# A change to a kernel

A Trainium2 kernel in raw Bass. Each change is traced through the code before it is run; then its result is given, and at the end why.

## The inputs

From the reference program:

~~~python
D_MODEL = 1024
BATCH = 1
SEQ = 256
DEPTH = 2
DEC_BATCH = 8
DEC_SEQ = 4
PAST_LEN = 1024
PAGE_SIZE = 128
N_EVEN = (DEPTH + 1) // 2
N_ODD = DEPTH // 2
HD_A = 64
D_A = D_MODEL // 2
H_A = D_A // HD_A
MOBA_BLOCK = 256
MOBA_TOPK = 3
Q_CHUNK = 16
N_BUCKETS = 32
MAX_DISTANCE = 128
C_CONV = D_MODEL // 2
CONV_W = 31
D_IN_EVEN = 3 * D_A + 2 * C_CONV
D_MIX_EVEN = D_A + C_CONV
D_GM = D_MODEL
GM_CHUNK = 128
G_C = 8
CG = D_GM // G_C
N_MEM = 256
H_X = 4
HD_X = D_MODEL // H_X
N_EXPERTS = 16
N_GROUPS = 4
EPG = N_EXPERTS // N_GROUPS
TOP_K = 2
D_FF = 512
ALPHA = (2 * DEPTH) ** 0.25
BETA = (8 * DEPTH) ** -0.25
LN_EPS = 1e-5
kernel_name = 'hybrid_moba_conv_gmlp_moe_decoder_step'
~~~

The reference program's inputs, by name, type and shape:

~~~text
x_prompt: float32 [1, 256, 1024]
x_sample: float32 [8, 4, 1024]
cache_k: float32 [1, 80, 128, 8, 64]
cache_v: float32 [1, 80, 128, 8, 64]
state_conv: float32 [1, 8, 30, 512]
cache_mem_k: float32 [2, 8, 256, 4, 256]
cache_mem_v: float32 [2, 8, 256, 4, 256]
page_table: int32 [8, 8]
mem_prompt: float32 [1, 256, 1024]
rel_bias: float32 [32, 8]
w_in_even: float32 [1, 1024, 2560]
conv_w: float32 [1, 31, 512]
conv_b: float32 [1, 512]
conv_ln_g: float32 [1, 512]
conv_ln_b: float32 [1, 512]
w_out_even: float32 [1, 1024, 1024]
w_in_odd: float32 [1, 1024, 2048]
sgu_ln_g: float32 [1, 1024]
sgu_ln_b: float32 [1, 1024]
sgu_w: float32 [1, 8, 128, 128]
sgu_b: float32 [1, 8, 128]
w_out_odd: float32 [1, 1024, 1024]
w_xq: float32 [2, 1024, 1024]
w_xkv: float32 [2, 1024, 2048]
w_xo: float32 [2, 1024, 1024]
w_router: float32 [1024, 16]
router_bias: float32 [16]
w_exp_gate: float32 [2, 16, 1024, 512]
w_exp_up: float32 [2, 16, 1024, 512]
w_exp_down: float32 [2, 16, 512, 1024]
ln_g: float32 [2, 3, 1024]
ln_b: float32 [2, 3, 1024]
~~~

## The kernel

This version passes the check below. Parts that the changes do not touch are left out, as marked.

~~~python
from contextlib import ExitStack
import numpy as np
import concourse.bass as bass
from concourse import mybir
ALU = mybir.AluOpType
ACT = mybir.ActivationFunctionType
X = mybir.AxisListType.X
F32 = mybir.dt.float32
I32 = mybir.dt.int32
BF16 = mybir.dt.bfloat16
P = 128
D = 1024
SEQ = 256
DB, DS = 8, 4
NTOK = SEQ + DB * DS
S0 = SEQ
DEPTH = 2
PAST, PAGE = 1024, 128
NPAGE = PAST // PAGE
# ... lines 20 to 22 left out
NB_BUCKET, MAXDIST = 32, 128
NMEM, HX, HDX = 256, 4, 256
NE, NG, EPG, DFF = 16, 4, 4, 512
FT = D // P
ALPHA = (2 * DEPTH) ** 0.25
# ... lines 28 to 30 left out
SLOTS = 6
KSTEPS, XSTEPS = 16, 8
PROMPT_SCORES_AFTER, PROMPT_VALUES_AFTER, MEMORY_VALUES_AFTER = 1, 10, 5
# ... lines 34 to 45 stand in the diff
def bucket(n):
    n = np.maximum(n, 0)
    half = NB_BUCKET // 2
# ... lines 49 to 52 left out
def shape_constants():
    c = np.zeros((P, NCONST), np.float32)
    c[:, C_ID:C_ID + P] = np.eye(P)
    row = np.arange(P)
# ... lines 57 to 68 left out
    c[32:, C_ONCE + 32:C_ONCE + 48] = 0
    c[:, C_LIMIT:C_LIMIT + NFURTHER] = CAP * np.arange(1, NFURTHER + 1) + 0.5
    c[:, C_PLACE:C_PLACE + NE] = CAP * np.arange(NE)
# ... lines 72 to 77 stand in the diff
        t[32 * j + bucket(n)[n >= 0], T_OH4 + np.arange(380)[n >= 0]] = 1
        k = np.arange(PAST)
# ... lines 80 to 84 left out
def unit_order():
# ... lines 86 to 89 left out
    for l in range(DEPTH):
# ... lines 91 to 96 left out
        u += [("memK", l, g, h) for g in range(2) for h in range(2)]
        u += [("memV", l, g, t) for g in range(2) for t in range(2)]
# ... lines 99 to 105 stand in the diff
def tile_order():
    t = []
    def add(stage, n, owners):
        t.extend((stage, i, owners[i % len(owners)]) for i in range(n))
# ... lines 110 to 150 left out
    for l in range(DEPTH):
# ... lines 152 to 190 left out
        if l + 1 < DEPTH:
            t.append((f"mk{l + 1}", 0, "s"))
        add(f"router{l}", 1, "s")
        add(f"xtok{l}", 6, "s")
# ... lines 195 to 201 stand in the diff
    return t
# ... lines 203 to 205 left out
def build(nc, x_prompt, x_sample, cache_k, cache_v, state_conv, cache_mem_k, cache_mem_v, page_table,
# ... lines 207 to 212 left out
    UIDX = {u: i for i, u in enumerate(units)}
# ... lines 214 to 222 left out
    with ExitStack() as ctx:
        def sb(name, shape, dt=F32):
            return ctx.enter_context(nc.sbuf_tensor(name, shape, dt))
# ... lines 226 to 235 stand in the diff
        parT = sb("parT", [P, FT, 14])
        cparT = sb("cparT", [P, 4, 34])
        wrt = sb("wrt", [P, FT, NE])
# ... lines 239 to 244 left out
        psS = ctx.enter_context(nc.psum_tensor("psS", [P, 2, 512], F32))
        psN = ctx.enter_context(nc.psum_tensor("psN", [P, 512], F32))
        psV = ctx.enter_context(nc.psum_tensor("psV", [P, 512], F32))
        def view(off, *shape):
            n = int(np.prod(shape))
            v = arena[:, off:off + n]
            if len(shape) == 2:
                return v.rearrange("p (a b) -> p a b", b=shape[1])
# ... lines 253 to 260 stand in the diff
        prow = view(1536, 1024)
# ... lines 262 to 267 left out
        xtok = view(7168, 3, 1024)
# ... lines 269 to 273 left out
        kT = view(12472, 4, NTOK)
        vtok = view(13624, 3, 512)
        SBIAS = view(15160, 1024)
        OBIAS = view(16184, 2, 32)
        PTP = view(16248, 2, 384)
        NOUGHT = SBIAS
        RB4 = view(17016, 32)
        SBL = view(17048, 128)
        ucmp = std[:, 0:128].rearrange("p (f m) -> p f m", f=4)
        tab16 = rs[:, 0:190].bitcast(BF16)
# ... lines 284 to 295 left out
        XPT = view(10240, 2, 512)
# ... lines 297 to 306 stand in the diff
        PICK = view(11664, 3, NE)
        MORE = view(11712, NE)
        BASE = view(11728, NE)
        SCAN = view(11744, NE)
        ROW = view(11760, 2, 3)
        WT = view(11766, 2, 3)
        IDX = arena[:, 11772:11778].bitcast(I32).rearrange("p (a b) -> p a b", b=3)
# ... lines 314 to 316 left out
        STEPI, LASTI = arena[:, 11812:11844].bitcast(I32), arena[:, 11844:11845].bitcast(I32)
        STATS = view(11848, 3, 2, 6)
        MV = view(11884, 3, 2)
        VE, SD, RS, NM = (view(11890 + 3 * i, 3) for i in range(4))
        ones = view(11904, P)
# ... lines 322 to 332 stand in the diff
        vT = view(0, 8, NTOK)
# ... lines 334 to 338 left out
        rows_of = [P, P, DB * DS]
        def dram(name, *shape):
            return nc.dram_tensor(name, shape, F32, kind="Internal").ap()
        by_slot = dram("by_slot", NROW, D)
        unit_in = [sem(f"unit_in{i}") for i in range(SLOTS)]
        values_used = sem("values_used")
        acc_full = sem("acc_full")
# ... lines 346 to 363 left out
        scores_read = sem("scores_read")
# ... lines 365 to 383 left out
        mem_in = [sem(f"mem_in{l}") for l in range(DEPTH)]
        qx_ready = sem("qx_ready")
# ... lines 386 to 401 stand in the diff
        norm_ready = sem("token_norm_ready")
# ... lines 403 to 406 left out
        y_left = sem("y_left")
# ... lines 408 to 413 stand in the diff
                self.h = sem(f"{tag}_h")
                self.turned = sem(f"{tag}_h_turned")
                self.ht = sem(f"{tag}_ht")
                self.down = sem(f"{tag}_down")
# ... lines 418 to 425 stand in the diff
        out_even = sem("out_even")
        out_mem = sem("out_mem")
        out_rest = sem("out_rest")
# ... lines 429 to 431 left out
        def slot_rows(c):
            return bass.ds(nc.s_assert_within(CAP * c, 0, NROW - CAP,
                                              skip_runtime_bounds_check_because="there are at most NCHUNK chunks"), CAP)
        def ACC(stage, i):
            return acc[:, TIDX[stage, i] % NACC, :]
        def full(eng, stage, i):
            eng.wait_ge(acc_full, FILLED[TIDX[stage, i] + 1])
# ... lines 439 to 441 left out
        def bank_free(pe, stage, i):
            n = TIDX[stage, i] - NACC
            while n >= 0 and OWNER[n] == "-":
                n -= NACC
            if n >= 0:
                pe.wait_ge(*emptied_by(n))
        def evacuated(eng, stage, i):
            eng.wait_ge(*emptied_by(TIDX[stage, i]))
# ... lines 450 to 452 left out
        def owned(who, stage, n):
# ... lines 454 to 466 stand in the diff
            return 8 * turn_of(nth)
# ... lines 468 to 484 left out
        def slot_free(sp, u):
            if u < SLOTS:
# ... lines 487 to 493 stand in the diff
                full(sp, *READER[k])
        block = ctx.enter_context(nc.Block())
        @block.sync
        def _(sp):
            sp.dma_start(xtok[:, 0:2, :], x_prompt[0].rearrange("(t p) d -> p t d", p=P)).then_inc(in_x, 16)
            sp.dma_start(xtok[0:32, 2, :], x_sample.rearrange("b s d -> (b s) d")).then_inc(in_x, 16)
            sp.dma_start(pages[:, :], page_table.rearrange("(a b) n -> a (b n)", a=1)).then_inc(in_pages, 16)
            def mat(w, n):
                return w[:, 512 * n:512 * n + 512].rearrange("(k p) n -> p k n", p=P)
            def load(u, dst8):
                kind = units[u]
                s = unit_in[u % SLOTS]
                if kind[0] in "KV":
                    cache = cache_k if kind[0] == "K" else cache_v
                    _, g, c = kind
                    for b4 in range(4):
                        for t in range(2):
                            at = (4 * g + b4) * NPAGE + 2 * c + t
                            page = sp.value_load(pages[0:1, at:at + 1], min_val=0, max_val=NPHYS - 1)
                            sp.dma_start(dst8[:, 2 * b4 + t, :],
                                         cache[0, bass.ds(page, 1)].rearrange("a t h d -> (a t) (h d)")).then_inc(s, 16)
                    return
                if kind[0] == "memK":
                    _, l, g, h = kind
                    d4 = slot(u).rearrange("p (b t n) -> p b t n", b=4, t=2)
                    for b4 in range(4):
                        rows = cache_mem_k[l, 4 * g + b4].rearrange("(t p) h d -> p t (h d)", p=P)
                        sp.dma_start(d4[:, b4], rows[:, :, 512 * h:512 * h + 512]).then_inc(s, 16)
                    return
                if kind[0] == "memV":
                    _, l, g, t = kind
                    d4 = slot(u).rearrange("p (b n) -> p b n", b=4)
                    for b4 in range(4):
                        rows = cache_mem_v[l, 4 * g + b4].rearrange("(t p) h d -> p t (h d)", p=P)
                        sp.dma_start(d4[:, b4], rows[:, t, :]).then_inc(s, 16)
# ... lines 529 to 533 left out
                else:
                    _, l, n = kind
                    src = mat({"out": (w_out_even, w_out_odd)[l][0], "xkv": w_xkv[l], "xq": w_xq[l],
                               "xo": w_xo[l]}[kind[0]], n)
                sp.dma_start(dst8, src).then_inc(s, 16)
            u = 0
            while u < len(units):
                if units[u] == ("K", 0, 0):
                    sp.wait_ge(in_pages, 16)
                if u == UIDX["V", 0, 0] + SLOTS:
                    sp.wait_ge(kt_read, KSTEPS)
                    sp.dma_start(memtok[0], mem_prompt[0].rearrange("(t p) d -> p t d", p=P)).then_inc(mem_in[0], 16)
                if units[u][0] != "moe":
                    slot_free(sp, u)
                    load(u, slot(u).rearrange("p (k n) -> p k n", k=8))
# ... lines 549 to 578 stand in the diff
                return pe.matmul(out, lhsT, rhs, start=first, stop=last)
            def project(stage, u, rhs, j0, ready=None, cols=NTOK, order=tuple(range(8))):
                W = slot(u).rearrange("p (k n) -> p k n", k=8)
                arrived(pe, u)
                for j in range(4):
# ... lines 584 to 589 left out
                    last.then_inc(acc_full, 1)
            def mean_tile(stage, zz, w1, n, ready):
# ... lines 592 to 595 left out
                last.then_inc(acc_full, 1)
            pe.wait_ge(in_const, 16)
            pe.wait_ge(in_x, 32)
            for i in range(8):
# ... lines 600 to 603 left out
                last.then_inc(acc_full, 1)
# ... lines 605 to 609 left out
            W = slot(2).rearrange("p (k n) -> p k n", k=8)
# ... lines 611 to 806 left out
            def cross(l):
# ... lines 808 to 905 left out
                for i in range(4):
# ... lines 907 to 912 left out
                    last.then_inc(acc_full, 1)
                if l + 1 < DEPTH:
                    memory_turned(l + 1)
# ... lines 916 to 941 stand in the diff
                bank_free(pe, f"router{l}", 0)
                for t, r in enumerate(rows_of):
# ... lines 944 to 948 left out
                last.then_inc(acc_full, 1)
                for i in range(6):
                    t, half = i // 2, i % 2
# ... lines 952 to 955 left out
                    last.then_inc(acc_full, 1)
# ... lines 957 to 960 left out
                for t in (3, 0, 1, 2):
                    for s_ in range(min(t + 1, 3)):
                        last = mm(R[:, NE * t:NE * t + NE], cst[:, C_BEFORE:C_BEFORE + P] if s_ == t else ones,
                                  MASK[:, s_, :], s_ == 0, s_ == min(t, 2))
# ... lines 965 to 1020 stand in the diff
                        bank_free(pe, f"xf{l}", f)
                        for t, r in enumerate(rows_of):
# ... lines 1023 to 1025 left out
                        last.then_inc(acc_full, 1)
            for l in range(DEPTH):
                if l:
# ... lines 1029 to 1033 left out
                    mean_tile("vvar", mixT, ones_d[:, :], 8, lambda k: pe.wait_ge(sq_v, k // 2 + 1))
                    pe.wait_ge(w_masked, 1)
                    for i in range(2):
# ... lines 1037 to 1039 left out
                        last.then_inc(acc_full, 1)
# ... lines 1041 to 1045 left out
                    last.then_inc(acc_full, 1)
                    for i in range(6):
                        t, half = i // 2, i % 2
# ... lines 1049 to 1080 left out
        def evac(eng, who, stage, n, body):
            for i in owned(who, stage, n):
                full(eng, stage, i)
                body(i, ACC(stage, i)).then_inc(emptied[who], 1)
# ... lines 1085 to 1092 left out
        def common(eng, who):
            copy, scale = copier(eng, who), scaler(eng, who)
            def rows(i):
                return P if i < 2 else 32
            def xkt(l, i):
                for n in (4 * i + 1, 4 * i + 3):
                    if OWNER[TIDX[f"xkt{l}", n]] != who:
                        continue
                    full(eng, f"xkt{l}", n)
                    if l == 0 and i == 0:
                        eng.wait_ge(slots_zero, 16 * NXT)
                    if 8 * l + i >= 2:
                        eng.wait_ge(xk_read, 8 * l + max(i - 1, 0))
                    copy(MKT[l][i % 2][:, n % 4 - 1:n % 4 + 1, :], two_banks(f"xkt{l}", n)).then_inc(emptied[who], 1)
            def kt(i, between=lambda n: None):
                for n in (4 * i + 1, 4 * i + 3):
                    full(eng, "kt", n)
                    if i >= 2:
                        eng.wait_ge(kt_read, i - 1)
                    copy(KT[:, i % 2, n % 4 - 1:n % 4 + 1, :], two_banks("kt", n)).then_inc(emptied[who], 1)
                    between(n)
            def cnew_left(l):
                eng.wait_ge(out_rest, 16 * (5, 6)[l])
            return dict(
# ... lines 1117 to 1130 left out
                mk=lambda l: evac(eng, who, f"mk{l}", 4, lambda i, a: copy(
# ... lines 1132 to 1135 left out
                mktok=lambda l: cnew_left(l) or evac(eng, who, f"mktok{l}", 4, lambda i, a: copy(
                    mktok[l][:, i // 2, 512 * (i % 2):512 * (i % 2) + 512], a)),
                xq=lambda l: evac(eng, who, f"xq{l}", 8, lambda i, a: scale(qT[:, i, :], a[:, 0:NTOK], HDX ** -0.5)),
# ... lines 1139 to 1147 stand in the diff
        def sample_rows(eng, who, g):
            copy = copier(eng, who)
            full(eng, f"pvt{g}", 0)
# ... lines 1151 to 1157 left out
            ins.then_inc(emptied[who], 1)
        def ptpo(eng, who, table, l=None):
            copy = copier(eng, who)
# ... lines 1161 to 1180 left out
        def _(dve):
            steps = [0]
            def link(ins):
                steps[0] += 1
                ins.then_inc(dve_step, 1)
                dve.wait_ge(dve_step, steps[0])
# ... lines 1187 to 1338 left out
            for l in range(DEPTH):
# ... lines 1340 to 1401 left out
                def mem_rows(g):
                    dve.wait_ge(values_used, 8 + 4 * l + 2 * g + 2)
                    dve.tensor_copy(XPV[:, 1, :], psN[:, :]).then_inc(xpv_ready, 1)
# ... lines 1405 to 1424 left out
                if l + 1 < DEPTH:
                    cm["memT"](l + 1)
# ... lines 1427 to 1432 stand in the diff
                sc, sel, cmp_ = RT[:, 48:96], RT[:, 96:144], RT[:, 144:336]
# ... lines 1434 to 1473 left out
                dve.tensor_tensor(POS, R[:, 0:48].rearrange("p (t e) -> p t e", t=3),
                                  BASE.unsqueeze(1).to_broadcast([P, 3, NE]), ALU.add).then_inc(emptied["v"], 1)
                evacuated(dve, f"rank{l}", 0)
                link(dve.tensor_tensor(POS, POS, MASK, ALU.mult))
# ... lines 1478 to 1492 stand in the diff
                link(dve.reciprocal(mx, mx))
                link(dve.tensor_tensor(COMB, tmp.rearrange("p (t e) -> p t e", t=3),
                                       mx.unsqueeze(2).to_broadcast([P, 3, NE]), ALU.mult))
                for pick in range(2):
# ... lines 1497 to 1528 stand in the diff
                    dve.wait_ge(gathered[t], 32 * (l + 1))
                    link(dve.scalar_tensor_tensor(out=YA[0:r, t, :], in0=YA[0:r, t, :], scalar=WT[0:r, 0, t:t + 1],
                                                  in1=XTOK[0:r, t, :], op0=ALU.mult, op1=ALU.add))
# ... lines 1532 to 1563 left out
        def _(act):
# ... lines 1565 to 1657 left out
            for l in range(DEPTH):
# ... lines 1659 to 1697 left out
                def mem_rows(g):
                    act.wait_ge(values_used, 8 + 4 * l + 2 * g + 2)
                    act.activation(XPV[:, 0, :], psV[:, :], ACT.Copy).then_inc(xpv_ready, 1)
# ... lines 1701 to 1717 left out
                    .then_inc(emptied["s"], 1)
# ... lines 1719 to 1742 stand in the diff
                    act.wait_ge(var_ready, 3 * l + t + 1)
# ... lines 1744 to 1751 left out
                if l + 1 < DEPTH:
                    evac(act, "s", f"xf{l}", 8, lambda f, a: act.activation(
                        xT[:, f, :], a[:, 0:NTOK], ACT.Identity, bias=parT[:, f, 3 * l + 8:3 * l + 9],
                        scale=parT[:, f, 3 * l + 2:3 * l + 3]))
        @block.gpsimd
        def _(pool):
# ... lines 1758 to 1767 left out
            pool.dma_start(rbias[:, :], router_bias.rearrange("(a e) -> a e", a=1).to_broadcast([P, NE])).then_inc(in_misc, 16)
# ... lines 1769 to 1787 left out
            pool.dma_start(new_conv_prompt[0, 0], cnew[0:30, 0, :]).then_inc(out_rest, 16)
            pool.dma_start(new_conv_sample[0, :, 26:30, :], cnew[0:32, 1, :]).then_inc(out_rest, 16)
# ... lines 1790 to 1806 left out
            for l in range(DEPTH):
                if l:
                    evacuated(pool, "vtok", 4), evacuated(pool, "vtok", 5)
                    pool.dma_start(new_gmlp_v[0].rearrange("b s d -> (b s) d"), gvtok[0:32, 2, :]).then_inc(out_rest, 16)
                if l == 0:
                    last_channels()
                    pool.wait_ge(scores_read, 2)
                    pool.memset(NOUGHT, 0.0).then_inc(nought, 1)
                    pool.wait_ge(nought, 1)
                    for n in range(NXT):
                        r = min(P, NROW - P * n)
                        pool.dma_start(by_slot[P * n:P * n + r], NOUGHT[0:r]).then_inc(slots_zero, 16)
                    full(pool, "xpo0", 3)
                    pool.dma_start(memtok[1], mem_prompt[0].rearrange("(t p) d -> p t d", p=P)).then_inc(mem_in[1], 16)
                for i in range(4):
# ... lines 1822 to 1848 stand in the diff
                    for pick, to in ((0, YA), (1, YB)):
                        pool.indirect_dma_start(to[0:r, t, :], None, by_slot,
                                                bass.IndirectOffsetOnAxis(IDX[0:r, pick, t:t + 1], 0)).then_inc(gathered[t], 16)
                if l == 0:
# ... lines 1853 to 1860 left out
                    pool.tensor_copy(W4R, W4.unsqueeze(2).to_broadcast([DS, 8, DB, DS])).then_inc(w_masked, 1)
# ... lines 1862 to 1872 left out
            pool.dma_start(y_prompt[0].rearrange("(t p) d -> p t d", p=P), YA[:, 0:2, :]).then_inc(out_rest, 16)
            pool.dma_start(y_sample.rearrange("b s d -> (b s) d"), YA[0:32, 2, :]).then_inc(out_rest, 16)
# ... lines 1875 to 1884 left out
def kernel(**inputs):
# ... lines 1886 to 1892 left out
    for name in _INS + list(consts):
        a = _np.ascontiguousarray(inputs[name] if name in inputs else consts[name])
        arrays[f"in_{name}"] = a
        args.append(nc.dram_tensor(f"in_{name}", a.shape, _mybir.dt.from_np(a.dtype), kind="ExternalInput").ap())
    for i, shape in enumerate(_OUTS):
        args.append(nc.dram_tensor(f"out_{i}", shape, _mybir.dt.float32, kind="ExternalOutput").ap())
# ... lines 1899 to 1901 left out
~~~

## The check

Each version is built for the chip and then run in the instruction-level simulator with its race detector on. The run must end, and the outputs must be finite and agree with the reference within bounds. A version can fail by a data race, a semaphore race, a deadlock, NaN or inf, wrong values, a read of memory that it has not written, or a refusal by the build. The simulator fills memory that was never written with NaN and refuses most reads of bytes that still belong to an earlier tile.

## Change 1, to the kernel above

~~~diff
--- before.py
+++ after.py
@@ -34,12 +34,13 @@
 UNIT = 8 * 512
 NACC = 4
 C_ID, C_OWN, C_IDX, C_FIRST, C_TRI = 0, 128, 192, 196, 200
-C_BEFORE, C_ONCE, C_LIMIT, C_PLACE, C_BLOCK, C_REP = 216, 344, 392, 400, 416, 448
-NCONST = 480
+C_BEFORE, C_ONCE, C_LIMIT, C_PLACE, C_BLOCK, C_REP, C_ROW = 216, 344, 392, 400, 416, 448, 480
+NCONST = 512
 CAP = 32
 NCHUNK = NE + (2 * NTOK - NE) // CAP
 NROW = CAP * NCHUNK
 NXT = -(-NROW // P)
+SETS = 3
 NFURTHER = -(-NTOK // CAP) - 1
 T_OH4, T_OHS = 0, 380
 NTABLE = 380 + PAST + DB * DS
@@ -72,6 +73,7 @@
     r = np.arange(32)
     c[:32, C_BLOCK:C_BLOCK + 32] = (r[:, None] // 4 == r[None, :] // 4) & (r[:, None] <= r[None, :])
     c[:4, C_REP:C_REP + 32] = np.tile(np.eye(4), 8)
+    c[:, C_ROW:C_ROW + CAP] = np.arange(CAP)
     t = np.zeros((P, NTABLE), np.float32)
     for j in range(4):
         n = np.arange(380) - 252 + 128 - j
@@ -99,7 +101,7 @@
         u += [("xo", l, n) for n in range(2)]
         if l + 1 < DEPTH:
             u += [("xkv", l + 1, n) for n in range(2)]
-        u += [("moe", l, n) for n in range(3 * NE)]
+        u += [("moe", l, n) for n in range(SLOTS)]
         if l + 1 < DEPTH:
             u += [("xkv", l + 1, n) for n in range(2, 4)]
     return u
@@ -195,7 +197,6 @@
         add(f"rank{l}", 1, "v")
         if l + 1 < DEPTH:
             t += [(f"mk{l + 1}", n, "s") for n in (1, 2, 3)]
-        add(f"xg{l}", 2 * NXT, "vs")
         if l + 1 < DEPTH:
             add(f"mv{l + 1}", 4, "s")
             add(f"xf{l}", 8, "vs")
@@ -226,10 +227,8 @@
         def sem(name):
             return ctx.enter_context(nc.semaphore(name))
         ring = sb("ring", [P, SLOTS, UNIT])
-        xT = sb("xT", [P, FT, NTOK])
-        zT = sb("zT", [P, FT, NTOK])
-        mixT = sb("mixT", [P, FT, NTOK])
-        qT = sb("qT", [P, FT, NTOK])
+        feats = sb("feats", [P, 4 * FT * NTOK])
+        xT, zT, mixT, qT = (feats[:, FT * NTOK * i:FT * NTOK * (i + 1)].rearrange("p (f m) -> p f m", f=FT) for i in range(4))
         arena = sb("arena", [P, 17408])
         cst = sb("cst", [P, NCONST])
         ones_d = sb("ones_d", [P, P])
@@ -253,8 +252,6 @@
             if len(shape) == 3:
                 return v.rearrange("p (a b c) -> p a b c", b=shape[1], c=shape[2])
             return v
-        def flat(t, a, b):
-            return t.rearrange("p f m -> p (f m)")[:, 0:a * b].rearrange("p (a b) -> p a b", b=b)
         ident = cst[:, C_ID:C_ID + P]
         KT = view(0, 8, 512).rearrange("p (s b) m -> p s b m", s=2)
         tab = view(0, NTABLE)
@@ -297,10 +294,9 @@
         QX = [arena[:, a:a + 2048].rearrange("p (b f m) -> p b f m", f=8, m=32) for a in (11264, 4096)]
         MKT = [[view(13312, 4, 512), view(15360, 4, 512)], [view(2048, 4, 512), view(15104, 4, 512)]]
         memtok = [view(2048, 2, 1024), view(8448, 2, 1024)]
-        XE = view(0, FT, NROW)
+        EXTRA = [arena[:, 0:UNIT], arena[:, UNIT:2 * UNIT], feats[:, 2 * FT * NTOK:2 * FT * NTOK + UNIT]]
         YA, YB = view(0, 3, 1024), view(3072, 3, 1024)
         XTOK = view(8448, 3, 1024)
-        XROWS = [flat(b, 2, 1024) for b in (zT, mixT, qT)]
         POS = view(11520, 3, NE)
         COMB = view(11568, 3, NE)
         MASK = view(11616, 3, NE)
@@ -322,11 +318,14 @@
         OVER = view(12032, NE, NFURTHER)
         RT = arena[:, 12128:12128 + 672]
         work = zT.rearrange("p f m -> p (f m)")
-        XS = work[:, 0:256].rearrange("p (f m) -> p f m", m=CAP)
-        SG = work[:, 256:512]
-        H = work[:, 512:768]
-        HT = work[:, 768:896].rearrange("p (j m) -> p j m", j=2)
-        YS = work[0:CAP, 896:1920]
+        XS = work[:, 0:256].rearrange("p (j m) -> p j m", j=2)
+        XR = work[:, 256:512]
+        SG = work[:, 512:768]
+        H = work[:, 768:1024]
+        HT = work[:, 1024:1152].rearrange("p (j m) -> p j m", j=2)
+        YS = work[:, 1152:1664]
+        PT, EQA, EQB = (work[:, 1664 + 96 * i:1760 + 96 * i].rearrange("p (t m) -> p t m", m=CAP) for i in range(3))
+        LEFT = work[:, 1952:1958].rearrange("p (a b) -> p a b", b=3)
         W4 = arena[0:DS, 10496:10528].rearrange("p (g t) -> p g t", g=8)
         W4R = arena[0:DS, 10528:10784].rearrange("p (g b t) -> p g b t", g=8, b=DB)
         GAMMA, BETA = view(12800, 1024), view(13824, 1024)
@@ -386,16 +385,13 @@
         comb_ready = sem("comb_ready")
         ranks_ready = sem("ranks_ready")
         scores_set = sem("router_scores_set")
-        slots_ready = sem("slots_ready")
-        scattered = sem("scattered")
         nought = sem("nought_set")
         slots_zero = sem("slots_zero")
-        rows_in = [sem(f"rows_in{i}") for i in range(3)]
+        extra_in = [sem(f"extra_in{i}") for i in range(3)]
         ones_ready = sem("rank_ones_ready")
         steps_ready = sem("steps_ready")
         x_scaled = sem("x_scaled")
-        gate_up_used = sem("gate_up_used")
-        down_used = sem("down_used")
+        expert_used = sem("expert_used")
         gathered = [sem(f"gathered{t}") for t in range(3)]
         var_ready = sem("token_var_ready")
         sd_ready = sem("token_sd_ready")
@@ -408,6 +404,11 @@
         y_right = sem("y_right")
         class Chunks:
             def __init__(self, tag):
+                self.table = sem(f"{tag}_table")
+                self.compared = sem(f"{tag}_compared")
+                self.picked = sem(f"{tag}_picked")
+                self.rows_out = sem(f"{tag}_rows_out")
+                self.rows_turned = sem(f"{tag}_rows_turned")
                 self.rows = sem(f"{tag}_x_rows")
                 self.gate_up = sem(f"{tag}_gate_up")
                 self.silu = sem(f"{tag}_silu")
@@ -418,8 +419,6 @@
                 self.y = sem(f"{tag}_y")
                 self.stored = sem(f"{tag}_y_stored")
         chunks = [Chunks(f"chunk{l}") for l in range(DEPTH)]
-        def matrix_done(sp, j, n):
-            sp.wait_ge((gate_up_used, gate_up_used, down_used)[j], n)
         g_in = sem("gmlp_in")
         w_masked = sem("w_masked")
         mixed = sem("mixed")
@@ -454,13 +453,19 @@
             return [i for i in range(n) if OWNER[TIDX[stage, i]] == who]
         def slot(u):
             return ring[:, u % SLOTS, :]
-        LANDED = []
+        def experts_in(j):
+            return -(-(NE - j // 3) // SETS)
+        LANDED, BEFORE = [], []
         total = [0] * SLOTS
         for n, k in enumerate(units):
-            total[n % SLOTS] += 16 * (8 if k[0] in "KV" else 4 if k[0][:3] == "mem" else 1)
+            BEFORE.append(total[n % SLOTS])
+            total[n % SLOTS] += 16 * (8 if k[0] in "KV" else 4 if k[0][:3] == "mem" else experts_in(k[2]) if k[0] == "moe" else 1)
             LANDED.append(total[n % SLOTS])
-        def arrived(eng, u, more=0):
-            eng.wait_ge(unit_in[u % SLOTS], LANDED[u] + more)
+        def arrived(eng, u):
+            eng.wait_ge(unit_in[u % SLOTS], LANDED[u])
+        def place(l, p, j):
+            u = UIDX["moe", l, 3 * p + j] if p < 2 else None
+            return (slot(u), unit_in[u % SLOTS], BEFORE[u]) if p < 2 else (EXTRA[j], extra_in[j], 16 * experts_in(6) * l)
         def turn_of(nth):
             return 2 * (nth // 3) + nth % 3
         def xr(nth):
@@ -487,7 +492,8 @@
                 return
             k = units[u - SLOTS]
             if k[0] == "moe":
-                matrix_done(sp, k[2] % 3, NE * k[1] + k[2] // 3 + 1)
+                p = k[2] // 3
+                sp.wait_ge(expert_used, NE * k[1] + p + 1 + SETS * (experts_in(3 * p) - 1))
             elif k[0] in ("V", "memV"):
                 sp.wait_ge(values_used, 4 * k[1] + k[2] + 1 if k[0] == "V" else 8 + 4 * k[1] + 2 * k[2] + k[3] + 1)
             else:
@@ -549,30 +555,26 @@
                     u += 1
                     continue
                 l = units[u][1]
-                def expert_pair(i, first):
-                    for j in range(6):
-                        if first:
-                            slot_free(sp, u + j)
-                        else:
-                            matrix_done(sp, j % 3, NE * l + j // 3 - 1 + 2 * i)
-                        e = 2 * i + j // 3
-                        w = (w_exp_gate, w_exp_up, w_exp_down)[j % 3]
-                        k = 8 if j % 3 < 2 else 4
-                        sp.dma_start(slot(u + j).rearrange("p (k n) -> p k n", k=k),
-                                     w[l, bass.ds(e, 1)].rearrange("a (k p) n -> p (a k) n", p=P))\
-                          .then_inc(unit_in[(u + j) % SLOTS], 16)
-                expert_pair(0, True)
-                sp.wait_ge(scattered, 16 * 6 * (l + 1))
-                for n in range(3):
-                    sp.dma_start(XROWS[n], by_slot[256 * n:256 * n + 256].rearrange("(t p) d -> p t d", p=P))\
-                      .then_inc(rows_in[n], 16)
-                full(sp, f"xg{l}", 3)
-                sp.dma_start(XROWS[0], by_slot[768:1024].rearrange("(t p) d -> p t d", p=P)).then_inc(rows_in[0], 16)
-                full(sp, f"xg{l}", 5)
-                sp.dma_start(XROWS[1][0:NROW - 1024, 0, :], by_slot[1024:NROW]).then_inc(rows_in[1], 16)
-                with sp.Fori(1, NE // 2) as i:
-                    expert_pair(i, False)
-                u += 3 * NE
+                def expert(e, p, n):
+                    for j in range(3):
+                        where, landed, _ = place(l, p, j)
+                        w = (w_exp_gate, w_exp_up, w_exp_down)[j]
+                        sp.dma_start(where.rearrange("p (k n) -> p k n", k=(8, 8, 4)[j]),
+                                     w[l, bass.ds(e, 1)].rearrange("a (k p) n -> p (a k) n", p=P)).then_inc(landed, 16)
+                for p in range(2):
+                    for j in range(3):
+                        slot_free(sp, u + 3 * p + j)
+                    expert(p, p, 0)
+                full(sp, f"var{3 * l + 1}", 0)
+                sp.wait_ge(out_mem, 32 * (l + 1))
+                expert(2, 2, 0)
+                with sp.Fori(1, NE // SETS) as n:
+                    for p in range(SETS):
+                        sp.wait_ge(expert_used, NE * l + 1 + p + SETS * (n - 1))
+                        expert(SETS * n + p, p, n)
+                sp.wait_ge(expert_used, NE * l + NE - SETS)
+                expert(NE - 1, 0, NE // SETS)
+                u += SLOTS
         @block.tensor
         def _(pe):
             def mm(out, lhsT, rhs, first, last):
@@ -916,26 +918,37 @@
                 mean_tile(f"var{nth}", mixT, ones_d[:, :], 8, lambda k: pe.wait_ge(squared, 4 * turn_of(nth) + k // 2 + 1))
                 if l + 1 < DEPTH:
                     memory_keys(l + 1, (0,))
+            def pick(S, c):
+                pe.wait_ge(S.table, c + 1)
+                for t in range(3):
+                    for q in range(4):
+                        last = mm(psN[32 * q:32 * q + 32, 0:256], PT[:, t, :], XTOK[:, t, 256 * q:256 * q + 256], t == 0, t == 2)
+                last.then_inc(S.picked, 1)
+            def turn_picked(S, c):
+                pe.wait_ge(S.rows_out, c + 1)
+                for j in range(2):
+                    last = pe.transpose(psN[:, P * j:P * j + P], XR[:, P * j:P * j + P], ident)
+                last.then_inc(S.rows_turned, 1)
             def gate_and_up(S, c, Wg, Wu):
                 pe.wait_ge(S.rows, c + 1)
                 for k in range(8):
                     for q in range(4):
-                        last = mm(psS[32 * q:32 * q + 32, 0, 0:256], XS[:, k, :],
+                        last = mm(psS[32 * q:32 * q + 32, 0, 0:256], XS[:, k % 2, 32 * (k // 2):32 * (k // 2) + 32],
                                   (Wg, Wu)[q // 2][:, k, 256 * (q % 2):256 * (q % 2) + 256], k == 0, k == 7)
                 last.then_inc(S.gate_up, 1)
             def turn_h(S, c):
                 pe.wait_ge(S.h, c + 1)
+                pe.wait_ge(S.y, c + 1)
                 for j in range(2):
-                    last = pe.transpose(psN[:, P * j:P * j + P], H[:, P * j:P * j + P], ident)
+                    last = pe.transpose(psV[:, P * j:P * j + P], H[:, P * j:P * j + P], ident)
                 last.then_inc(S.turned, 1)
             def down(S, c, Wd):
-                pe.wait_ge(S.y, c + 1)
                 pe.wait_ge(S.ht, c + 1)
                 for k in range(4):
                     for q in range(4):
                         last = mm(psV[32 * q:32 * q + 32, 0:256], HT[:, k % 2, 32 * (k // 2):32 * (k // 2) + 32],
                                   Wd[:, k, 256 * q:256 * q + 256], k == 0, k == 3)
-                return last.then_inc(S.down, 1)
+                last.then_inc(S.down, 1)
             def mark(signal):
                 mm(acc[0:32, 3, 511:512], ident[:, 0:32], ident[:, 0:1], True, True).then_inc(signal, 1)
             def experts(l):
@@ -965,56 +978,35 @@
                 last.then_inc(acc_full, 1)
                 if l + 1 < DEPTH:
                     memory_keys(l + 1, (1, 2, 3))
-                for i in range(2 * NXT):
-                    t, half = i // 2, i % 2
-                    r = min(P, NROW - P * t)
-                    if half == 0 and t % 2 == 0:
-                        pe.wait_ge(rows_in[t // 2 % 3], 16 * (1 + t // 6 + (2 * l if t // 2 % 3 < 2 else l)))
-                    bank_free(pe, f"xg{l}", i)
-                    for f in range(4):
-                        at = 512 * half + P * f
-                        last = pe.transpose(ACC(f"xg{l}", i)[:, P * f:P * f + r], XROWS[t // 2 % 3][0:r, t % 2, at:at + P],
-                                            ident[0:r, 0:r])
-                    last.then_inc(acc_full, 1)
-                for i in range(2 * NXT):
-                    evacuated(pe, f"xg{l}", i)
+                S = chunks[l]
+                for i in range(6):
+                    evacuated(pe, f"xtok{l}", i)
+                pick(S, 0)
+                turn_picked(S, 0)
+                def expert(e, p, n):
+                    W = []
+                    for j in range(3):
+                        where, landed, before = place(l, p, j)
+                        W.append(where.rearrange("p (k n) -> p k n", k=(8, 8, 4)[j]))
+                        pe.wait_ge(landed, before + 16 + 16 * n)
+                    extra = pe.value_load(STEPI[0:1, bass.ds(2 * e, 1)], min_val=0, max_val=NFURTHER)
+                    first = pe.value_load(STEPI[0:1, bass.ds(2 * e + 1, 1)], min_val=0, max_val=NCHUNK - 1)
+                    with pe.Fori(0, extra + 1) as j:
+                        c = first + j
+                        gate_and_up(S, c, W[0], W[1])
+                        pick(S, c + 1)
+                        turn_h(S, c)
+                        turn_picked(S, c + 1)
+                        down(S, c, W[2])
+                    mark(expert_used)
                 pe.wait_ge(steps_ready, l + 1)
-                S = chunks[l]
-                u0 = UIDX["moe", l, 0]
-                def matrices(e):
-                    return [slot(u0 + 3 * (e % 2) + j).rearrange("p (k n) -> p k n", k=(8, 8, 4)[j]) for j in range(3)]
-                def expert_in(e, j, pairs_on):
-                    arrived(pe, u0 + 3 * (e % 2) + j, 16 * pairs_on)
-                def expert(e, n, i, into):
-                    Wg, Wu, Wd = matrices(e)
-                    extra = pe.value_load(STEPI[0:1, bass.ds(2 * n, 1)], min_val=0, max_val=NFURTHER)
-                    first = pe.value_load(STEPI[0:1, bass.ds(2 * n + 1, 1)], min_val=0, max_val=NCHUNK - 1)
-                    expert_in(e, 2, i)
-                    with pe.If(extra > 0):
-                        with pe.Fori(0, extra) as j:
-                            c = first + j
-                            gate_and_up(S, c + 1, Wg, Wu)
-                            down(S, c, Wd)
-                            turn_h(S, c + 1)
-                    c = first + extra
-                    mark(gate_up_used)
-                    if into is not None:
-                        Ng, Nu, _ = matrices(e + 1)
-                        expert_in(e + 1, 0, into), expert_in(e + 1, 1, into)
-                        gate_and_up(S, c + 1, Ng, Nu)
-                    down(S, c, Wd)
-                    mark(down_used)
-                    if into is not None:
-                        turn_h(S, c + 1)
-                Wg, Wu, _ = matrices(0)
-                expert_in(0, 0, 0), expert_in(0, 1, 0)
-                gate_and_up(S, 0, Wg, Wu)
-                turn_h(S, 0)
-                with pe.Fori(0, NE // 2 - 1) as i:
-                    expert(0, 2 * i, i, i)
-                    expert(1, 2 * i + 1, i, i + 1)
-                expert(0, NE - 2, NE // 2 - 1, NE // 2 - 1)
-                expert(1, NE - 1, NE // 2 - 1, None)
+                for i in range(3 if l + 1 < DEPTH else 0):
+                    evacuated(pe, f"mk{l + 1}", i + 1)
+                evacuated(pe, f"rank{l}", 0)
+                with pe.Fori(0, NE // SETS) as n:
+                    for p in range(SETS):
+                        expert(SETS * n + p, p, n)
+                expert(NE - 1, 0, NE // SETS)
                 if l + 1 < DEPTH:
                     memory_values(l + 1)
                     for f in range(8):
@@ -1139,9 +1131,6 @@
                 xkt=xkt,
                 xtok=lambda l: evac(eng, who, f"xtok{l}", 6, lambda i, a: copy(
                     XTOK[0:rows_of[i // 2], i // 2, 512 * (i % 2):512 * (i % 2) + 512], a[0:rows_of[i // 2], :])),
-                xg=lambda l: evac(eng, who, f"xg{l}", 2 * NXT, lambda i, a: copy(
-                    XE[:, 4 * (i % 2):4 * (i % 2) + 4, P * (i // 2):min(P * (i // 2) + P, NROW)],
-                    a.rearrange("p (f m) -> p f m", f=4)[:, :, 0:min(P, NROW - P * (i // 2))])),
                 vtok=lambda: evac(eng, who, "vtok", 6, lambda i, a: copy(
                     gvtok[0:rows(i // 2), i // 2, 512 * (i % 2):512 * (i % 2) + 512], a[0:rows(i // 2), :])),
             )
@@ -1427,6 +1416,8 @@
                 normalise(3 * l + 1)
                 dve.memset(RT[:, 48:96], 1.0).then_inc(scores_set, 1)
                 dve.memset(ones, 1.0).then_inc(ones_ready, 1)
+                dve.memset(XTOK[32:64, 2, :], 0.0)
+                dve.memset(XTOK[64:128, 2, :], 0.0)
                 dve.memset(MV, 0.0).then_inc(chunks[l].y, 1)
                 evacuated(dve, f"router{l}", 0)
                 dve.wait_ge(in_misc, 16)
@@ -1478,15 +1469,27 @@
                 dve.tensor_reduce(ROW[:, 0, :], POS, X, ALU.max)
                 link(dve.tensor_reduce(ROW[:, 1, :], POS, X, ALU.add))
                 link(dve.tensor_tensor(ROW[:, 1, :], ROW[:, 1, :], ROW[:, 0, :], ALU.subtract))
-                dve.tensor_copy(IDX, ROW).then_inc(slots_ready, 1)
+                S = chunks[l]
+                row = cst[:, C_ROW:C_ROW + CAP].unsqueeze(1).to_broadcast([P, 3, CAP])
+                def table(c):
+                    dve.wait_ge(S.table, c)
+                    compare(c)
+                def compare(c):
+                    dve.tensor_tensor(EQA, LEFT[:, 0, :].unsqueeze(2).to_broadcast([P, 3, CAP]), row, ALU.is_equal)
+                    dve.tensor_tensor(EQB, LEFT[:, 1, :].unsqueeze(2).to_broadcast([P, 3, CAP]), row, ALU.is_equal)                       .then_inc(S.compared, 1)
+                    dve.wait_ge(S.compared, c + 1)
+                    dve.tensor_tensor(PT, EQA, EQB, ALU.add)
+                    dve.tensor_scalar(LEFT, LEFT, -float(CAP), None, ALU.add).then_inc(S.table, 1)
+                link(dve.tensor_copy(LEFT, ROW))
+                compare(0)
                 link(dve.tensor_copy(STEPS.rearrange("p (e j) -> p e j", j=2)[:, :, 0], MORE))
                 link(dve.tensor_scalar(STEPS.rearrange("p (e j) -> p e j", j=2)[:, :, 1], BASE, 1.0 / CAP, None, ALU.mult))
                 link(dve.tensor_tensor(LASTF, MORE[:, NE - 1:NE], STEPS[:, 2 * NE - 1:2 * NE], ALU.add))
+                dve.tensor_copy(IDX, ROW)
                 dve.tensor_copy(STEPI, STEPS)
                 dve.tensor_copy(LASTI, LASTF).then_inc(steps_ready, 1)
-                dve.wait_ge(out_mem, 32 * (l + 1))
-                cm["xg"](l)
-                full(dve, f"xg{l}", 2 * NXT - 1)
+                dve.wait_ge(S.picked, 1)
+                table(1)
                 dve.memset(H[0:64, :], 0.0)
                 link(dve.tensor_tensor(tmp, sc, top, ALU.mult))
                 link(dve.tensor_reduce(mx, tmp.rearrange("p (t e) -> p t e", t=3), X, ALU.add))
@@ -1497,32 +1500,24 @@
                     link(dve.tensor_tensor(PICK, POS, ROW[:, pick, :].unsqueeze(2).to_broadcast([P, 3, NE]), ALU.is_equal))
                     link(dve.tensor_tensor(PICK, PICK, COMB, ALU.mult))
                     link(dve.tensor_reduce(WT[:, pick, :], PICK, X, ALU.add))
-                S = chunks[l]
-                def hidden(c):
+                def chunk(c):
                     dve.wait_ge(S.silu, c + 1)
                     dve.tensor_tensor(H[64:128, :], SG[64:128, :], psS[64:128, 0, 0:256], ALU.mult).then_inc(S.h, 1)
-                def hidden_turned(c):
                     dve.wait_ge(S.turned, c + 1)
-                    dve.tensor_copy(HT, psN[:, 0:256].rearrange("p (j m) -> p j m", j=2)[:, :, 64:128]).then_inc(S.ht, 1)
-                def rows_out(c):
+                    dve.tensor_copy(HT, psV[:, 0:256].rearrange("p (j m) -> p j m", j=2)[:, :, 64:128]).then_inc(S.ht, 1)
+                    table(c + 2)
+                def rows_left(c, to):
                     dve.wait_ge(S.down, c + 1)
-                    for q in range(4):
-                        last = dve.tensor_copy(YS[:, 256 * q:256 * q + 256], psV[32 * q:32 * q + 32, 0:256])
-                    last.then_inc(S.y, 1)
+                    dve.tensor_copy(to, psV[:, 0:256]).then_inc(S.y, 1)
                 dve.wait_ge(steps_ready, l + 1)
                 last = dve.value_load(LASTI[0:1, 0:1], min_val=NE - 1, max_val=NCHUNK - 1)
-                hidden(0)
-                hidden_turned(0)
-                hidden(1)
-                rows_out(0)
-                hidden_turned(1)
-                with dve.Fori(1, last) as c:
-                    hidden(c + 1)
-                    dve.wait_ge(S.stored, 16 * c)
-                    rows_out(c)
-                    hidden_turned(c + 1)
-                dve.wait_ge(S.stored, 16 * last)
-                rows_out(last)
+                for c in range(2):
+                    chunk(c)
+                    rows_left(c, YS[:, 256 * c:256 * c + 256])
+                with dve.Fori(2, last + 1) as c:
+                    chunk(c)
+                    dve.wait_ge(S.stored, 64 * (c - 1))
+                    rows_left(c, YS[:, bass.ds((c & 1) * 256, 256)])
                 dve.wait_ge(x_scaled, l + 1)
                 def z_rows(t):
                     r = rows_of[t]
@@ -1719,24 +1714,21 @@
                 cm["xtok"](l)
                 if l + 1 < DEPTH:
                     memory_keys(l + 1, (1, 2, 3))
-                act.wait_ge(out_mem, 32 * (l + 1))
-                cm["xg"](l)
                 S = chunks[l]
-                def take(c, at):
-                    act.activation(XS, XE[:, :, at], ACT.Copy).then_inc(S.rows, 1)
-                def silu(c):
+                def rows_in_order(c):
+                    act.wait_ge(S.picked, c + 1)
+                    act.activation(XR, psN[:, 0:256], ACT.Copy).then_inc(S.rows_out, 1)
+                    act.wait_ge(S.rows_turned, c + 1)
+                    act.activation(XS, psN[:, 0:256].rearrange("p (j m) -> p j m", j=2), ACT.Copy).then_inc(S.rows, 1)
+                rows_in_order(0)
+                act.wait_ge(steps_ready, l + 1)
+                last = act.value_load(LASTI[0:1, 0:1], min_val=NE - 1, max_val=NCHUNK - 1)
+                with act.Fori(0, last + 1) as c:
                     act.wait_ge(S.gate_up, c + 1)
                     act.activation(SG[64:128, :], psS[0:64, 0, 0:256], ACT.Silu).then_inc(S.silu, 1)
-                for i in range(2 * NXT):
-                    evacuated(act, f"xg{l}", i)
-                act.wait_ge(steps_ready, l + 1)
-                last = act.value_load(LASTI[0:1, 0:1], min_val=NE - 1, max_val=NCHUNK - 1)
-                take(0, slice(0, CAP))
-                silu(0)
-                with act.Fori(0, last) as c:
-                    take(c + 1, slot_rows(c + 1))
-                    act.wait_ge(S.h, c + 1)
-                    silu(c + 1)
+                    rows_in_order(c + 1)
+                act.activation(XTOK[:, 0:2, :], XTOK[:, 0:2, :], ACT.Copy, scale=ALPHA)
+                act.activation(XTOK[0:32, 2, :], XTOK[0:32, 2, :], ACT.Copy, scale=ALPHA).then_inc(x_scaled, 1)
                 if l + 1 < DEPTH:
                     memory_values(l + 1, (0, 1))
                 for t, r in enumerate(rows_of):
@@ -1822,27 +1814,23 @@
                     evacuated(pool, f"mv{l}", i), evacuated(pool, f"mktok{l}", i)
                 pool.dma_start(new_mem_v[l, 0].rearrange("(t p) h d -> p t (h d)", p=P), mvtok[l]).then_inc(out_mem, 16)
                 pool.dma_start(new_mem_k[l, 0].rearrange("(t p) h d -> p t (h d)", p=P), mktok[l]).then_inc(out_mem, 16)
-                for i in range(6):
-                    evacuated(pool, f"xtok{l}", i)
-                pool.wait_ge(slots_zero, 16 * NXT)
-                pool.wait_ge(slots_ready, l + 1)
-                for t, r in enumerate(rows_of):
-                    for pick in range(2):
-                        pool.indirect_dma_start(by_slot, bass.IndirectOffsetOnAxis(IDX[0:r, pick, t:t + 1], 0),
-                                                XTOK[0:r, t, :], None).then_inc(scattered, 16)
                 if l + 1 == DEPTH:
                     pool.dma_start(GAMMA, ln_g[l, 2:3].to_broadcast([P, D])).then_inc(ln_rows, 16)
                     pool.dma_start(BETA, ln_b[l, 2:3].to_broadcast([P, D])).then_inc(ln_rows, 16)
-                pool.wait_ge(scattered, 16 * 6 * (l + 1))
-                pool.tensor_scalar(XTOK[:, 0:2, :], XTOK[:, 0:2, :], ALPHA, None, ALU.mult)
-                pool.tensor_scalar(XTOK[0:32, 2, :], XTOK[0:32, 2, :], ALPHA, None, ALU.mult).then_inc(x_scaled, 1)
                 S = chunks[l]
+                pool.wait_ge(slots_zero, 16 * NXT)
                 pool.wait_ge(steps_ready, l + 1)
                 last = pool.value_load(LASTI[0:1, 0:1], min_val=NE - 1, max_val=NCHUNK - 1)
-                with pool.Fori(0, last + 1) as c:
+                def store(rows, at):
+                    for q in range(4):
+                        pool.dma_start(by_slot[rows, 256 * q:256 * q + 256], YS[32 * q:32 * q + 32, at]).then_inc(S.stored, 16)
+                pool.wait_ge(S.y, 2)
+                store(slice(0, CAP), slice(0, 256))
+                with pool.Fori(1, last + 1) as c:
                     pool.wait_ge(S.y, c + 2)
-                    pool.dma_start(by_slot[slot_rows(c)], YS).then_inc(S.stored, 16)
-                pool.wait_ge(S.stored, 16 * last + 16)
+                    pool.wait_ge(S.stored, 64 * c)
+                    store(slot_rows(c), bass.ds((c & 1) * 256, 256))
+                pool.wait_ge(S.stored, 64 * last + 64)
                 pool.tensor_tensor(SPARE, LASTF[0:1], LASTF[0:1], ALU.add).then_inc(all_stored, 1)
                 pool.wait_ge(all_stored, l + 1)
                 for t, r in enumerate(rows_of):
~~~

### Trace

1. Hunks in order.
- Constants: C_ROW=480, NCONST 512, SETS=3; shape_constants writes 0..31 at C_ROW.
- Units: moe 48 → 6 per layer. Tiles: xg leaves the list.
- xT, zT, mixT, qT become slices of feats. XE and XROWS go; EXTRA[0..2] come (arena 0:4096, 4096:8192, feats 4608:8704).
- work (zT) is laid out anew: XS, XR, SG, H, HT, YS, PT, EQA, EQB, LEFT.
- Semaphores: slots_ready, scattered, rows_in, gate_up_used, down_used go; extra_in, expert_used and five per Chunks come.
- LANDED/BEFORE/place/slot_free count experts.
- SP: three sets of expert matrices.
- PE: pick and turn_picked in psN, turn_h moves to psV, one mark per expert.
- DVE: XTOK padding memsets, table/compare, chunk, rows_left. ACT: rows_in_order, ALPHA scaling.
- Pool: no scatter, earlier GAMMA/BETA load, four stores per chunk.

2. Layout of work, which has 2304 columns: XS 0:256, XR 256:512, SG 512:768, H 768:1024, HT 1024:1152, YS 1152:1664, PT 1664:1760, EQA to 1856, EQB to 1952, LEFT 1952:1958. Nothing overlaps. feats has the bytes of the four old tensors and cst grows by 128 B per partition, so space is no question.

3. Expert loading. Set p=0 takes experts 0,3,..,15 (6), p=1 takes 1,..,13 (5), p=2 takes 2,..,14 (5). `experts_in(j)` gives 6 for j=0..2, 5 for 3..5, 5 for 6. LANDED adds 96 or 80. PE waits `before + 16 + 16 * n`: n=0 gives +16, n=4 gives +80, and expert 15 with n=5 gives +96. EXTRA starts layer 1 at 80. All agree.

4. Reuse. SP for n=1,p=0 waits expert_used ≥ 16l+1 (expert 0 done); n=4,p=2 waits 16l+1+2+9 = 16l+12 (expert 11 done) before expert 14. Expert 15 waits 16l+13 (expert 12 done). slot_free after the loop: p=0 gives 1+15=16, p=1 gives 2+12=14, which is expert 13. The mark is a later matmul in PE order, and TensorE matmuls complete in program order according to the Trainium skill, so it covers the reads.

5. Does mark hurt a live tile? It writes acc bank 3. PE first waits for xtok, mk1..3 and rank to be evacuated. router precedes rank on DVE, and mk0 precedes the later mk tiles on ACT. No reader of bank 3 is left.

6. EXTRA against earlier data. SP waits `full(sp, f"var{3 * l + 1}", 0)`: the variance matmuls have read mixT, and the matmuls that read qT precede them on PE. `sp.wait_ge(out_mem, 32 * (l + 1))` covers the memory outputs leaving SBUF. The old XE covered arena 0:8448 and XROWS most of mixT/qT, so data kept through the experts cannot sit in most of this space. The columns newly covered are mixT's last 256. The load can now begin before rank; normalise's scratch and the mk destination are left out, so this is a residual risk. YA/YB are gathered into 0:6144 only after all_stored, by which time expert 14 has ended.

7. The selection table. LEFT is a linked copy of ROW. compare(0) makes EQA, EQB, waits compared ≥ 1, writes PT, then lowers LEFT by 32; table becomes 1. table(1) waits picked ≥ 1 so PT is free, and table ≥ 1. table(c+2) in chunk(c) follows turned ≥ c+1; PE issues pick(c+1) before turn_h(c), so PT has been read. For c=0: table(2) waits table ≥ 2, which table(1) gives. For c=last: table(last+2) touches only DVE's data after the last pick.

8. Padding. Rows 32..127 of token tile 2 have MASK 0, so POS is 0 and PT there is 2 in column 0 of chunk 0. Their XTOK rows would be stale or NaN, but `dve.memset(XTOK[32:64, 2, :], 0.0)` and the 64:128 one precede the table increment that PE awaits. They contribute 0. The two memsets touch partitions disjoint from ACT's evacuation, and follow normalise, hence the cross attention reads of XPT.

9. Row order. pick puts feature 256q+m of row r at psN[32q+r, m]. Each quadrant gets start at t=0 and accumulates t=1,2; the flag clears bits per quadrant, so the interleaving over q is sound. The transpose puts feature 128(2q+j)+m' at XS[m', j, 32q+r], and gate_and_up reads `XS[:, k % 2, 32 * (k // 2)...]` for k=2q+j. Correct.

10. psN. pick(c+1) follows gate_and_up(c), which waited rows ≥ c+1, so ACT's last read is done. turn_picked waits rows_out ≥ c+2. ACT awaits picked and rows_turned. XR and XS are rewritten only after those. No two engines meet in the bank.

11. psV. turn_h waits h ≥ c+1 and y ≥ c+1; y starts at 1 through the MV memset, so rows_left(c-1) is done. down waits ht. rows_left waits down. H's lower half is zeroed before the first h. psS and SG: the next gate_and_up follows turn_h's wait on h, so DVE has read both.

12. Cycle check at c=0: PE gate_and_up(0) needs rows 1 (ACT), pick(1) needs table 2 (DVE after picked 1), turn_h(0) needs h 1 ← silu 1 ← gate_up 1, turn_picked(1) needs rows_out 2 ← picked 2. down needs ht. DVE's table(2) waits nothing further on PE. At c=last ACT does rows_in_order(last+1) and PE has picked it. Counts balance.

13. YS and stores. rows_left(c) for c≥2 waits stored ≥ 64(c-1): chunks 0..c-2 have left, c=2 needs 64. Pool waits y ≥ c+2 and stored ≥ 64c before four DMAs, so only one chunk is in flight per threshold and no early increments can mix. The quadrant q of YS goes to columns 256q. Gather follows 64·last+64. The zero fill is awaited by slots_zero before the first store.

14. XTOK scaling moved to ACT after its loop, where picked ≥ last+2 has been seen; DVE reads after x_scaled. IDX is written before the steps_ready increment on DVE, which Pool awaits.

15. GAMMA/BETA (arena 12800:14848) now load in layer 1 after Pool's mv and mktok waits, no longer after slots_ready. Is something there still read? QX[0] and MKT[0] are layer 0's; QX[1] and MKT[1] lie elsewhere (4096:6144, 2048:4096, from 15104). mktok/mvtok were already unordered with this load through out_mem. Other views there are left out, so this stays open.

16. Weighing: no fault follows from printed lines. The riskiest new accesses are the EXTRA loads, closed by the var and out_mem waits, and the earlier GAMMA load, which rests on unseen views. If it fails, a data race there is likeliest. The forecast is a pass.

Verdict before the run: it passes the check (chance of passing: 74 in 100).

### Result

The version passed the check. It also gave the right result on a Trainium2 chip.

## Why change 1 passed

A near version failed with a data race:

~~~text
RaceCondition: Single-core race (core 0)
READ(arena) without proper synchronization with prior op WRITE(arena) which is Activation instruction #388, but this READ is only synchronized with Activation instructions through #387.
Prior Instruction I-8965 : ACT Activation wait:S[acc_full]>=391 out=[dt.float32@arena_set+9984:[[17408, 128], [1, 512]]] in=[dt.float32@acc_set:[[2048, 128], [1, 512]], 0, 1, 0] func=ActivationFunctionType.Copy  update:S[emptied_by_act]++1
[cut]
~~~

From that version to this one (the hunks that bear on the fault; 6 others are left out):

~~~diff
--- before.py
+++ after.py
@@ -976,4 +980,6 @@
                     memory_keys(l + 1, (1, 2, 3))
                 S = chunks[l]
+                for i in range(6):
+                    evacuated(pe, f"xtok{l}", i)
                 pick(S, 0)
                 turn_picked(S, 0)
@@ -997,6 +1003,4 @@
                 for i in range(3 if l + 1 < DEPTH else 0):
                     evacuated(pe, f"mk{l + 1}", i + 1)
-                for i in range(6):
-                    evacuated(pe, f"xtok{l}", i)
                 evacuated(pe, f"rank{l}", 0)
                 with pe.Fori(0, NE // SETS) as n:
~~~

The easiest break is the first `pick(S, 0)`. It reads all three tiles of XTOK, which ACT fills while emptying the xtok tiles (all owned "s"). Its own wait, `pe.wait_ge(S.table, c + 1)`, is met by DVE and does not cover all of ACT's fills of XTOK. In the passing version the loop `evacuated(pe, f"xtok{l}", i)` for i in 0..5 stands before `pick(S, 0)`, so PE waits for ACT's increments of emptied first.

The near version had that loop only after `pick(S, 0)` and `turn_picked(S, 0)`, ahead of the expert loop. Its message names an ACT Copy to arena+9984. XTOK starts at 8448, and 9984 - 8448 = 1536, which is tile 1, second half: xtok tile 3. The reader was synchronised through ACT #387, not #388. The message cuts off before naming the reader, but between the loop's two places only `pick(S, 0)` reads XTOK.

The deciding rule is from the code and the message: a read of what another engine wrote needs a wait, direct or through a chain of waits, that covers the writer's instruction. The Trainium skill says likewise that engines run in parallel and synchronise only through semaphores. Before the change, Pool's `evacuated(pool, f"xtok{l}", i)` protected the scatter that read XTOK; the change removed both.

The trace in hindsight. The forecast was right. The buffer and semaphore counts of steps 3, 4, 7, 12 and 13 recount correctly, but the deciding order was not closed: step 5 names PE's xtok wait only for the bank that mark writes, and step 8 orders only DVE's padding memsets before `pick`. Nowhere is ACT's fill of XTOK tied to the first pick. Steps 6 and 15 leave doubts on unseen views; the pass settles them for this run, and the right chip result agrees without proving every order. Step 8's zero MASK and its claim about normalise and XPT, and the left-out parts of step 6, rested on unprinted lines.

To carry over. When a matmul takes over reading a buffer that a DMA read before, look for a wait of the reading engine that covers each writer, directly or through a chain, ahead of its first read, not merely somewhere before the loop.
